# A change to a kernel

A Trainium2 kernel in Tile for eight cores. Each change is traced through the code before it is run; then its result is given, and at the end why.

## The inputs

From the reference program:

~~~python
D_MODEL = 2048
BATCH = 1
SEQ = 256
DEPTH = 1
CHUNK = 64
H_A = 8
DK_A = 128
DV_A = 128
D_A = H_A * DK_A
H_B = 8
DH_B = 128
D_B = H_B * DH_B
N_PAST_CHUNKS = 8
BAND = N_PAST_CHUNKS + 1
REL_FUTURE = CHUNK - 1
REL_PAST = 2 * CHUNK - 1
N_REL = REL_FUTURE + REL_PAST + 1
D_FF = -(-8 * D_MODEL // (3 * 256)) * 256
N_IN = 4 * D_A + 3 * D_B + 2 * D_MODEL
EPS = 1e-6
kernel_name = "hybrid_hgrn2_chunkattn_gated_block"
_drawn_inputs = setup_float32
def setup_float32(seed: int = 0) -> dict:
    key = jax.random.key(0)
    ks = jax.random.split(key, 16)
    f32 = jnp.float32
    def nrm(k, shape, scale):
        return jax.random.normal(k, shape, f32) * scale
    return {
        "x": nrm(ks[0], (BATCH, SEQ, D_MODEL), 1.0),
        "w_in": nrm(ks[1], (DEPTH, D_MODEL, N_IN), D_MODEL ** -0.5),
        "b_gate": nrm(ks[2], (DEPTH, 2 * D_MODEL), 0.02),
        "norm_mix": 1.0 + nrm(ks[3], (DEPTH, D_MODEL), 0.02),
        "norm_ffn": 1.0 + nrm(ks[4], (DEPTH, D_MODEL), 0.02),
        "hgrn_lb_logits": nrm(ks[5], (DEPTH + 1, D_A), 0.5),
        "hgrn_out_gain": 1.0 + nrm(ks[6], (DEPTH, D_A), 0.02),
        "q_gain": 1.0 + nrm(ks[7], (DEPTH, DH_B), 0.02),
        "k_gain": 1.0 + nrm(ks[8], (DEPTH, DH_B), 0.02),
        "rel_bias": nrm(ks[9], (DEPTH, H_B, N_REL), 0.1),
        "w_proj_a": nrm(ks[10], (DEPTH, D_A, D_MODEL), D_A ** -0.5),
        "w_proj_b": nrm(ks[11], (DEPTH, D_B, D_MODEL), D_B ** -0.5),
        "w_out": nrm(ks[12], (DEPTH, D_MODEL, D_MODEL), D_MODEL ** -0.5),
        "w_ffn_in": nrm(ks[13], (DEPTH, D_MODEL, 2 * D_FF), D_MODEL ** -0.5),
        "w_ffn_out": nrm(ks[14], (DEPTH, D_FF, D_MODEL), D_FF ** -0.5),
    }
def setup_float32(seed=0):
    import zlib
    import numpy as np
    out = dict(_drawn_inputs(seed))
    spreads = {}
    factors = {'b_gate': 8.0,
     'norm_mix': 5.508,
     'norm_ffn': 16.623,
     'hgrn_lb_logits': 2.881,
     'hgrn_out_gain': 7.943,
     'q_gain': 8.0,
     'k_gain': 8.0,
     'rel_bias': 24.472}
    for name, (base, spread) in spreads.items():
        noise = np.random.default_rng([zlib.crc32(name.encode()), seed]).standard_normal(out[name].shape)
        drawn = base * np.exp(spread * noise) if base else spread * noise
        out[name] = __import__('jax').numpy.asarray(drawn.astype(out[name].dtype))
    for name, factor in factors.items():
        out[name] = (out[name] * factor).astype(out[name].dtype)
    return out
def setup_inputs():
    return {k: jnp.asarray(v).astype(jnp.bfloat16) for k, v in setup_float32(0).items()}
~~~

## The kernel

This version passes the check below. Parts that the changes do not touch are left out, as marked.

~~~python
import numpy as np
import ml_dtypes
from concourse import bass, mybir
ACT = mybir.ActivationFunctionType
OP = mybir.AluOpType
BF = mybir.dt.bfloat16
F32 = mybir.dt.float32
I32 = mybir.dt.int32
AX = mybir.AxisListType
GROUPS = [list(range(8))]
EIGHT = ("core_a", "core_b", "hbm")
EPS = 1e-6
D = 2048
KT = 16
FH = 704
SYNC = mybir.DependencyInfo(mybir.DependencyClass.Sync, mybir.DependencyReason.DATA)
LEVELS = (128, 64, 32, 16, 8, 4, 2, 1)
C_ID, C_J, C_MASK, C_BLK = 0, 128, 256, 448
def input_shard_spec():
    return {
        "norm_ffn": (None, EIGHT),
        "hgrn_lb_logits": (None, EIGHT),
        "hgrn_out_gain": (None, EIGHT),
        "rel_bias": (None, EIGHT, None),
        "w_proj_a": (None, None, EIGHT),
        "w_proj_b": (None, None, EIGHT),
        "w_out": (None, None, EIGHT),
        "w_ffn_out": (None, None, EIGHT),
    }
def _constants():
    c = np.zeros((128, 576), np.float32)
    c[:, C_ID : C_ID + 128] = np.eye(128)
    c[:, C_J : C_J + 128] = np.eye(128)[::-1]
    s = (np.arange(128) % 32)[:, None]
    t = np.arange(32)[None, :]
    for j, b in enumerate((16, 8, 4, 2, 1)):
        ok = (s // (2 * b) == t // (2 * b)) & (s % (2 * b) < b) & (t % (2 * b) >= b)
        c[:, C_MASK + 32 * j : C_MASK + 32 * j + 32] = ok
    c[:, C_MASK + 160 : C_MASK + 192] = s == t
    c[:, C_BLK : C_BLK + 128] = (np.arange(128)[:, None] // 32) == (np.arange(128)[None, :] // 32)
    return c.astype(ml_dtypes.bfloat16)
def kernel(tc, ins, outs):
    nc = tc.nc
    V, S, P, T, Q = nc.vector, nc.scalar, nc.gpsimd, nc.tensor, nc.sync
    out = outs[0]
    consts = nc.inline_tensor(_constants(), name="consts_tab")
    relx = nc.dram_tensor("relx", [384], BF)
# ... lines 48 to 52 left out
    ):
        def bank(pool=psA):
            return pool.tile([128, 512], F32, name="bank", tag="bank")
        def bankb():
            return bank(psB)
        def tl(shape, dt, name, tag=None):
            return sb.tile(shape, dt, name=name, tag=tag or name)
        cst = tl([128, 576], BF, "cst")
        zid = tl([128, 384], BF, "zid")
        ones = tl([128, 1], BF, "ones")
        ident = cst[:, C_ID : C_ID + 128]
        anti = cst[:, C_J : C_J + 128]
        mask = cst[:, C_MASK : C_MASK + 192]
        blk = cst[:, C_BLK : C_BLK + 128]
        w_fq = tl([128, 2, KT, 128], BF, "w_fq", "s_fq")
        w_qk = tl([128, KT, 256], BF, "w_qk", "s_b")
        w_ig = tl([128, KT, 256], BF, "w_ig", "s_ig")
        w_v = tl([128, 1, KT, 128], BF, "w_v")
        w_g = tl([128, KT, 512], BF, "w_g", "s_g")
        w_pa = tl([128, 8, 256], BF, "w_pa")
        w_pb = tl([128, 8, 256], BF, "w_pb")
        w_o = tl([128, KT, 256], BF, "w_o")
        w_fhi = tl([128, KT, 2, 320], BF, "w_fhi")
        w_half = tl([128, KT, 2, 64], BF, "w_half", "s_half")
        w_flo = tl([128, KT, 2, 384], BF, "w_flo")
        x_own = tl([128, 2, 256], BF, "x_own")
        x_sb = tl([128, 2, D], BF, "x_sb", "s_x")
        hT = tl([128, KT, 256], BF, "hT", "s_h")
        rmix = tl([16, 128], BF, "rmix")
        rows = tl([16, 128], BF, "rows")
        gmix = tl([128, 16], F32, "gmix")
        cols = tl([128, 16], F32, "cols")
        onesf = tl([128, 256], F32, "onesf")
# ... lines 86 to 89 left out
        V.memset(ones[:], 1.0)
        V.memset(zid[:], 0.0)
        def rpow(dst, src):
            P.tensor_scalar(dst, src, EPS, None, OP.add)
            P.tensor_tensor(dst, dst, mhalf[:, 0 : src.shape[-1]], OP.pow)
        snd = [tl([128, 8, 2, 128], BF, "snd_qk", "s_y"), tl([128, 8, 2, 128], BF, "snd_ig", "s_yB")]
        for t in snd:
            V.memset(t[:], 0.0)
        order = []
        depth = [4]
        def load(dst, src, after=None):
            n = depth[0]
            i = Q.dma_start(out=dst, in_=src).ins
            for dep in ([order[-n].name] if len(order) >= n else []) + ([after.name] if after else []):
                tc.add_manual_dep(i, dep, SYNC, reason="load order")
            order.append(i)
            return i
        Q.dma_start(out=rmix[:], in_=ins["norm_mix"][0, :].rearrange("(k p) -> k p", p=128))
        Q.dma_start(out=cst[:, 0:128], in_=consts[:, 0:128])
        for h in range(2):
            for c in range(2):
                Q.dma_start(out=x_sb[:, h, 1024 * c : 1024 * c + 1024], in_=ins["x"][0, 128 * h : 128 * h + 128, 1024 * c : 1024 * c + 1024])
        tc.keep_in_program_order(S.preload_act_table_set("exp_and_others"))
        P.dma_start(out=rows[6:8], in_=ins["hgrn_lb_logits"][:, :])
        P.dma_start(out=rows[8:9], in_=ins["q_gain"][:, :])
        P.dma_start(out=rows[9:10], in_=ins["k_gain"][:, :])
        P.dma_start(out=rows[0:2], in_=ins["norm_ffn"][0, :].rearrange("(k p) -> k p", p=128))
        pid_q = nc.sync.partition_id()
        pid_p = nc.gpsimd.partition_id()
        slot_s = (nc.scalar.partition_id() % 4) * 2
        slot_v = (nc.vector.partition_id() % 4) * 2
        from_v = nc.vector.partition_id() // 2
        rel_row = tl([1, 384], BF, "rel_row")
        gain_bc = tl([128, 128], BF, "gain_bc")
        for j in range(2):
            P.dma_start(
                out=rows[2 + 2 * j : 4 + 2 * j],
                in_=ins["b_gate"][0, bass.ds(pid_p * 256 + D * j, 256)].rearrange("(k p) -> k p", p=128),
            )
        P.dma_start(out=rel_row[:, 64:255], in_=ins["rel_bias"][0, :, :])
        P.dma_start(out=cst[:, 128:576], in_=consts[:, 128:576])
        P.dma_start(out=gain_bc[:], in_=ins["hgrn_out_gain"][0, :].partition_broadcast(128))
        wi = ins["w_in"][0].rearrange("(k p) n -> p k n", p=128)
        def load_heads(dst, ty, ks, after=None):
            for k in ks:
                load(dst[:, k : k + 4], wi[:, k : k + 4, bass.ds(pid_q * 128 + 1024 * ty, 128)], after)
                after = None
        def load_pair(dst, c0):
            for k in range(0, KT, 4):
                load(dst[:, k : k + 4], wi[:, k : k + 4, bass.ds(pid_q * 256 + c0, 256)])
        def load_gates(j, ks, after=None):
            for k in ks:
                load(
                    w_g[:, k : k + 4, 256 * j : 256 * j + 256],
                    wi[:, k : k + 4, bass.ds(pid_q * 256 + 7168 + D * j, 256)],
                    after,
                )
                after = None
        K4 = range(0, KT, 4)
        load_pair(w_qk, 4096)
        load_heads(w_fq[:, 0], 1, K4)
        load_heads(w_fq[:, 1], 0, K4[:2])
        def load_proj():
            for w, nm in ((w_pb, "w_proj_b"), (w_pa, "w_proj_a")):
                for k in range(0, 8, 4):
                    load(w[:, k : k + 4], ins[nm][0].rearrange("(k p) n -> p k n", p=128)[:, k : k + 4])
        def load_out(after):
            for k in range(0, KT, 4):
                load(w_o[:, k : k + 4], ins["w_out"][0].rearrange("(k p) n -> p k n", p=128)[:, k : k + 4], after if k == 0 else None)
        wf = ins["w_ffn_in"][0].rearrange("(r e p) n -> p e r n", e=2, p=128)
        def load_ffn(hi, ks, after):
            t, c0, w = (w_fhi, 384, 320) if hi else (w_flo, 0, 384)
            n = ks.step
            for k in ks:
                for u in range(2):
                    load(t[:, k : k + n, u], wf[:, k // 8, k % 8 : k % 8 + n, bass.ds(pid_q * FH + 5632 * u + c0, w)], after)
                    after = None
        pc = bankb()
        T.matmul(pc[:, 0:16], rmix[:], ident[0:16, 0:16], start=True, stop=True)
        V.tensor_copy(gmix[:], pc[:, 0:16])
        ss = tl([128, 2], F32, "ss")
        rstd = tl([128, 2], F32, "rstd")
        junk = tl([128, D], BF, "junk", "s_E")
        diag = tl([128, 256], F32, "diag")
        R = tl([128, 256], F32, "R")
        hbg = tl([128, 4], F32, "hbg")
        lb = tl([128, 8], F32, "lb")
        qk = tl([128, 1], F32, "qk")
        G = tl([128, 256], BF, "G")
        c1, c2, c4, nc4 = (lb[:, i : i + 1] for i in (2, 3, 4, 5))
        def square(h):
            S.activation(junk[:], x_sb[:, h], ACT.Square, scale=D**-0.5, accum_out=ss[:, h : h + 1])
        for h in range(2):
            if h == 0:
                square(0)
            for g4 in range(4):
                pt = bank()
                for j in range(4):
                    k = 4 * g4 + j
                    T.matmul(pt[:, 128 * j : 128 * j + 128], x_sb[:, h, 128 * k : 128 * k + 128], ident, start=True, stop=True)
                if h == 1 and g4 % 2 == 1:
                    for j in range(4):
                        k = 4 * g4 + j
                        S.activation(hT[:, k, 128 * h : 128 * h + 128], pt[:, 128 * j : 128 * j + 128], ACT.Copy, scale=gmix[:, k : k + 1])
                else:
                    V.tensor_tensor(
                        hT[:, 4 * g4 : 4 * g4 + 4, 128 * h : 128 * h + 128],
                        pt[:].rearrange("p (k t) -> p k t", k=4),
                        gmix[:, 4 * g4 : 4 * g4 + 4].unsqueeze(2).to_broadcast([128, 4, 128]),
                        OP.mult,
                    )
        square(1)
        V.tensor_copy(zid[:, 128:256], ident)
        trow = tl([1, 128], BF, "trow")
        srow = tl([1, 128], BF, "srow")
# ... lines 205 to 207 left out
        V.memset(srow[:, 64:128], -1e30)
        V.tensor_copy(rel_row[:, 0:64], rel_row[:, 64:65].to_broadcast([1, 64]))
        V.tensor_copy(rel_row[:, 255:384], rel_row[:, 254:255].to_broadcast([1, 129]))
        rpow(rstd[:], ss[:])
        for h in range(2):
            V.tensor_scalar(diag[:, 128 * h : 128 * h + 128], ident, rstd[:, h : h + 1], None, OP.mult)
        P.dma_start(out=relx[:].rearrange("(o n) -> o n", o=1), in_=rel_row[:])
        def tables():
            T.matmul(pc[:, 16:32], rows[:], ident[0:16, 0:16], start=True, stop=True)
            V.tensor_copy(cols[:], pc[:, 16:32])
            V.tensor_tensor(lb[:, 0:1], cols[:, 7:8], cols[:, 6:7], OP.subtract)
            S.activation(lb[:, 0:1], lb[:, 0:1], ACT.Exp)
            V.tensor_tensor(qk[:], cols[:, 8:9], cols[:, 9:10], OP.mult)
            V.tensor_scalar(hbg[:], cols[:, 2:6], 0.5, None, OP.mult)
            V.tensor_scalar(lb[:, 0:1], lb[:, 0:1], 1.0, None, OP.add)
            V.tensor_scalar(qk[:], qk[:], 128.0**-0.5, None, OP.mult)
            V.reciprocal(lb[:, 1:2], lb[:, 0:1])
            V.tensor_scalar(lb[:, 2:3], lb[:, 1:2], 0.5, 0.5, OP.mult, OP.add)
            V.tensor_scalar(lb[:, 3:4], lb[:, 1:2], -0.5, 0.5, OP.mult, OP.add)
            V.tensor_scalar(lb[:, 4:5], lb[:, 1:2], -0.25, 0.25, OP.mult, OP.add)
            V.tensor_scalar(lb[:, 5:6], lb[:, 1:2], 0.25, -0.25, OP.mult, OP.add)
        def scale_rows():
            pR = bankb()
            for h in range(2):
                w = slice(128 * h, 128 * h + 128)
                T.matmul(pR[:, w], onesf[:, 0:128], diag[:, w], start=True, stop=True)
            S.copy(R[:], pR[:, 0:256])
        xfq = tl([128, 2, 256], F32, "xfq")
        th = tl([128, 2, 256], F32, "th")
        lf = tl([128, 256], F32, "lf")
        b = tl([128, 256], F32, "b")
        k_ = tl([128, 256], BF, "k_")
        q_ = tl([128, 256], BF, "q_")
        d = tl([128, 8, 256], F32, "d", "s_x")
        E_ = tl([128, 8, 256], BF, "E", "s_E")
        qke = tl([128, 16, 256], BF, "qke", "s_qk")
        qe, ke = qke[:, 0:8], qke[:, 8:16]
        natB = tl([128, 2, 256], BF, "natB")
        natI = tl([128, 2, 256], BF, "natI")
        natV = tl([128, 256], BF, "natV")
        def sides(ap, B):
            v = ap.rearrange("p (n w) -> p n w", w=2 * B)
            return v[:, :, 0:B], v[:, :, B : 2 * B]
        def level_diff(ls, p1, p2):
            for l in ls:
                B = LEVELS[l]
                bl, br = sides(b[:], B)
                dl, dr = sides(d[:, l], B)
                mid = bl[:, :, B - 1 : B].to_broadcast([128, 128 // B, B])
                (P if B in p1 else V).tensor_tensor(dl, mid, bl, OP.subtract)
                (P if B in p2 else V).tensor_tensor(dr, br, mid, OP.subtract)
        def level_mult(l0, l1):
            n = l1 - l0
            V.tensor_tensor(ke[:, l0:l1], E_[:, l0:l1], k_[:].unsqueeze(1).to_broadcast([128, n, 256]), OP.mult)
            V.tensor_tensor(qe[:, l0:l1], E_[:, l0:l1], q_[:].unsqueeze(1).to_broadcast([128, n, 256]), OP.mult)
        def project(w):
            p = [bank() for _ in range(2)]
            n = w.shape[-1]
            for k in range(KT):
                for h in range(2):
                    T.matmul(p[h][:, 0:n], hT[:, k, 128 * h : 128 * h + 128], w[:, k], start=k == 0, stop=k == KT - 1)
                if k % 4 == 3 and k < KT - 1:
                    yield
            result["nat"] = p
        def hgrn_front():
            V.tensor_tensor(xfq[:, 0], pfq[0][:, 0:256], R[:], OP.mult)
            S.activation(th[:, 0], xfq[:, 0], ACT.Tanh, scale=0.5)
            S.preload_act_table_set("natural_log_exp_and_others")
            S.activation(lf[:], th[:, 0], ACT.Ln, bias=c1, scale=c2)
            V.tensor_scalar(k_[:], th[:, 0], nc4, c4, OP.mult, OP.add)
        def hgrn_scan():
            V.tensor_tensor_scan(b[:], onesf[:], lf[:], 0.0, OP.mult, OP.add)
            level_diff(range(0, 3), (32,), (32,))
            S.preload_act_table_set("exp_and_others")
            S.activation(E_[:, 0:3], d[:, 0:3], ACT.Exp)
            V.tensor_tensor(xfq[:, 1], pfq[1][:, 0:256], R[:], OP.mult)
            S.activation(th[:, 1], xfq[:, 1], ACT.Tanh, scale=0.5)
        def hgrn_front2():
            level_diff(range(3, 8), (16, 4), (8, 2))
            V.scalar_tensor_tensor(q_[:], th[:, 1], 1.0, xfq[:, 1], OP.add, OP.mult)
            S.activation(E_[:, 3:6], d[:, 3:6], ACT.Exp)
            S.activation(E_[:, 6:8], d[:, 6:8], ACT.Exp)
        def hgrn_mid():
            for l, B in enumerate(LEVELS[:3]):
                el, er = sides(E_[:, l], B)
                V.tensor_tensor(sides(ke[:, l], B)[0], el, sides(k_[:], B)[0], OP.mult)
                V.tensor_tensor(sides(qe[:, l], B)[1], er, sides(q_[:], B)[1], OP.mult)
            level_mult(3, 6)
        anchors = {}
        result = {}
        def attention():
            s4 = tl([128, 4], F32, "s4")
            r4 = tl([128, 4], F32, "r4")
            jk = tl([128, 128], BF, "jk")
            for c in range(2):
                S.activation(jk[:], natB[:, 0, 128 * c : 128 * c + 128], ACT.Square, scale=128**-0.5, accum_out=s4[:, c : c + 1])
            kk = tl([128, 2, 128], F32, "kk")
            V.scalar_tensor_tensor(kk[:].rearrange("p h c -> p (h c)"), natB[:, 1], 1.0 / 128, natB[:, 1], OP.mult, OP.mult)
            V.reduce_sum(s4[:, 2:4], kk[:], axis=AX.X)
            rpow(r4[:], s4[:])
            yield
            qn = tl([128, 4, 128], BF, "qn")
            pt = bankb()
            for c in (2, 3, 0, 1):
                V.tensor_scalar(qn[:, c], natB[:, c // 2, 128 * (c % 2) : 128 * (c % 2) + 128], r4[:, c : c + 1], None, OP.mult)
                T.matmul(pt[:, 128 * c : 128 * c + 128], qn[:, c], ident, start=True, stop=True)
            yield
            qT = tl([128, 256], BF, "qT")
            kT = tl([128, 256], BF, "kT")
            S.copy(kT[:], pt[:, 256:512])
            S.activation(qT[:], pt[:, 0:256], ACT.Copy, scale=qk[:])
            yield
            sc = bankb()
            for h, j in ((0, 0), (1, 0), (1, 1)):
                o = sc[:, 128 * (h + j) : 128 * (h + j) + 128]
                T.matmul(o, G[:, 0:128] if j == h else G[:, 128:256], anti, start=True, stop=False)
                if j == h:
                    T.matmul(o, trow[:], srow[:], start=False, stop=False)
                T.matmul(o, qT[:, 128 * h : 128 * h + 128], kT[:, 128 * j : 128 * j + 128], start=False, stop=True)
            yield
            mx = [tl([128, 1], F32, f"mx{h}") for h in range(2)]
            sm = [tl([128, 1], F32, f"sm{h}") for h in range(2)]
            pr = [tl([128, 128 + 128 * h], BF, f"pr{h}") for h in range(2)]
            ws = [slice(0, 128), slice(128, 384)]
            for h in range(2):
                V.reduce_max(mx[h][:], sc[:, ws[h]], axis=AX.X)
                V.tensor_scalar(mx[h][:], mx[h][:], -1.0, None, OP.mult)
                S.activation(pr[h][:], sc[:, ws[h]], ACT.Exp, bias=mx[h][:], accum_out=sm[h][:])
            yield
            for h in range(2):
                V.reciprocal(sm[h][:], sm[h][:])
            for h in range(2):
                V.tensor_scalar(pr[h][:], pr[h][:], sm[h][:], None, OP.mult)
            pp = bankb()
            for c in range(3):
                T.matmul(pp[:, 128 * c : 128 * c + 128], pr[0][:] if c == 0 else pr[1][:, 128 * c - 128 : 128 * c], ident, start=True, stop=True)
            pT = tl([128, 384], BF, "pT")
            S.copy(pT[:], pp[:, 0:384])
            yield
            po = bankb()
            T.matmul(po[:, 0:128], natV[:, 0:128], pT[:, 0:128], start=True, stop=True)
            T.matmul(po[:, 128:256], natV[:, 0:128], pT[:, 128:256], start=True, stop=False)
            T.matmul(po[:, 128:256], natV[:, 128:256], pT[:, 256:384], start=False, stop=True)
            ys = tl([128, 256], BF, "ysB")
            anchors["yB"] = S.activation(ys[:], po[:, 0:256], ACT.Copy, scale=0.5).ins
            result["yB"] = ys
        sc_a = bankb()
        V.memset(sc_a[:, 0:256], 0.0)
        def hgrn_scores():
            sc = sc_a
            sd = bankb()
            T.matmul(sd[:, 384:512], ke[:, 0, 0:128], qe[:, 0, 128:256], start=True, stop=True)
            for h in range(2):
                t0 = 128 * h
                T.matmul(sc[0:64, t0 + 64 : t0 + 128], ke[:, 1, t0 : t0 + 64], qe[:, 1, t0 + 64 : t0 + 128], start=True, stop=True)
                for m in range(2):
                    s0 = t0 + 64 * m
                    T.matmul(sc[64 * m : 64 * m + 32, s0 + 32 : s0 + 64], ke[:, 2, s0 : s0 + 32], qe[:, 2, s0 + 32 : s0 + 64], start=True, stop=True)
            for h in range(2):
                for m in range(4):
                    w = slice(128 * h + 32 * m, 128 * h + 32 * m + 32)
                    for j in range(6):
                        kk = ke[:, 3 + j, w] if j < 5 else k_[:, w]
                        qq = qe[:, 3 + j, w] if j < 5 else q_[:, w]
                        c = 192 * h + 32 * j
                        T.matmul(sd[32 * m : 32 * m + 32, c : c + 32], kk, qq, start=True, stop=True)
            xT = tl([128, 128], BF, "xT")
            S.copy(xT[:], sd[:, 384:512])
            yield
            mk = tl([128, 2, 6, 32], F32, "mk")
            V.tensor_tensor(
                mk[:],
                sd[:, 0:384].rearrange("p (h j t) -> p h j t", h=2, j=6),
                mask.rearrange("p (j t) -> p j t", j=6).unsqueeze(1).to_broadcast([128, 2, 6, 32]),
                OP.mult,
            )
            red = tl([128, 2, 32], F32, "red")
            V.reduce_sum(red[:], mk[:].rearrange("p h j t -> p h t j"), axis=AX.X)
            yield
            ex = tl([128, 2, 4, 32], F32, "ex")
            for h in range(2):
                V.tensor_tensor(ex[:, h], red[:, h].unsqueeze(1).to_broadcast([128, 4, 32]), blk.rearrange("p (m t) -> p m t", m=4), OP.mult)
            sT = tl([128, 2, 128], BF, "sT")
            V.tensor_tensor(sT[:], ex[:].rearrange("p h m t -> p h (m t)"), sc[:, 0:256].rearrange("p (h t) -> p h t", h=2), OP.add)
            result["xT"], result["sT"] = xT, sT
        def hgrn_out():
            xT, sT = result["xT"], result["sT"]
            po = bankb()
            T.matmul(po[:, 0:128], sT[:, 0], natI[:, 0, 0:128], start=True, stop=True)
            T.matmul(po[:, 128:256], xT[:], natI[:, 0, 0:128], start=True, stop=False)
            T.matmul(po[:, 128:256], sT[:, 1], natI[:, 0, 128:256], start=False, stop=True)
            so = tl([128, 4], F32, "so")
            jk = tl([128, 128], BF, "jk2")
            ya = tl([128, 2, 128], BF, "ya")
            for h in range(2):
                S.activation(jk[:], po[:, 128 * h : 128 * h + 128], ACT.Square, scale=128**-0.5, accum_out=so[:, h : h + 1])
            rpow(so[:, 2:4], so[:, 0:2])
            yield
            gg = result["gg"]
            py = bankb()
            for h in range(2):
                V.scalar_tensor_tensor(ya[:, h], po[:, 128 * h : 128 * h + 128], so[:, 2 + h : 3 + h], gg[:, h], OP.mult, OP.mult)
                T.matmul(py[:, 128 * h : 128 * h + 128], ya[:, h], ident, start=True, stop=True)
            ys = tl([128, 256], BF, "ysA")
            anchors["yA"] = S.activation(ys[:], py[:, 0:256], ACT.Copy, scale=0.25).ins
            result["yA"] = ys
        def gate_a():
            gg = tl([128, 2, 128], F32, "gg")
            gv = natI[:, 1].rearrange("p (h c) -> p h c", h=2)
            S.activation(gg[:], gv, ACT.Tanh, scale=0.5)
            V.scalar_tensor_tensor(gg[:], gg[:], 1.0, gv, OP.add, OP.mult)
            V.tensor_tensor(gg[:], gg[:], gain_bc[:].unsqueeze(1).to_broadcast([128, 2, 128]), OP.mult)
            result["gg"] = gg
        def gates():
            eg = tl([128, 4, 256], F32, "eg", "s_eg")
            result["eg"] = eg
            for c in range(4):
                pg = bank()
                for k in range(KT):
                    T.matmul(pg[:, 0:256], w_g[:, k, 128 * c : 128 * c + 128], hT[:, k], start=k == 0, stop=k == KT - 1)
                    if k % 8 == 7 and k < KT - 1:
                        yield
                xg = tl([128, 256], F32, f"xg{c}", ("xfq", "th")[c % 2])
                V.tensor_tensor(xg[:], pg[:, 0:256], R[:], OP.mult)
                S.activation(eg[:, c], xg[:], ACT.Tanh, bias=hbg[:, c : c + 1], scale=0.5)
                yield
        def warm(n):
            p = bank()
            for _ in range(n):
                T.matmul(p[:, 0:384], ident, zid[:], start=True, stop=True)
        def run(gen, n):
            for _ in range(n):
                next(gen, None)
        rcv = [tl([128, 8, 2, 128], BF, "rcv_qk", "s_half"), tl([128, 8, 2, 128], BF, "rcv_ig", "s_eg")]
        pqk, pig, pv = project(w_qk), project(w_ig), project(w_v[:, 0])
        att, scores = attention(), hgrn_scores()
        with tc.collective(replica_groups=GROUPS, shared_outs=[t[:] for t in rcv], sems=2) as cc0:
            sems0 = list(cc0.sems)
            def swap(i, dst):
                p = result["nat"]
                pv = [t[:, 0:256].rearrange("p (a c) -> p a c", a=2) for t in p]
                S.activation(snd[i][:, bass.ds(slot_s, 2), 0], pv[0], ACT.Copy, scale=rstd[:, 0:1])
                anchors[f"s{i}"] = V.tensor_scalar(snd[i][:, bass.ds(slot_v, 2), 1], pv[1], rstd[:, 1:2], None, OP.mult).ins
                inc = cc0.remote_dma_broadcast_einops(rcv[i][:], snd[i][:], remote_sem=sems0[i], rearrange="R p S h f -> S p R h f")
                cc0.wait_inc(sems0[i], inc, acquire=[rcv[i][:]])
            def unpack(i, dst):
                V.tensor_copy(
                    dst[:].rearrange("p (z o) hf -> p z o hf", o=1),
                    rcv[i][:].rearrange("p (z s) h f -> p z s (h f)", z=2)[:, :, bass.ds(from_v, 1)],
                )
            def heads(i, z):
                for k in range(KT):
                    T.matmul(pfq[i][:, 0:256], w_fq[:, i, k], hT[:, k], start=k == 0, stop=k == KT - 1)
                    if z and k == 3:
                        z()
            run(pqk, 4)
            swap(0, natB)
            P.tensor_copy(x_own[:], x_sb[:, :, bass.ds(pid_p * 256, 256)])
            P.dma_start(out=G[:], in_=bass.AP(relx, 0, [[1, 128], [1, 256]]))
            load_heads(w_fq[:, 1], 0, K4[2:], anchors["s0"])
            load_pair(w_ig, 2048)
            load_heads(w_v[:, 0], 6, K4)
            load_gates(0, K4[:2])
            pfq = [bank() for _ in range(2)]
            tables()
            heads(0, scale_rows)
            hgrn_front()
            unpack(0, natB)
            run(att, 1)
            heads(1, None)
            hgrn_scan()
            run(pig, 2)
            run(att, 1)
            hgrn_front2()
            run(att, 1)
            run(pig, 2)
            hgrn_mid()
            swap(1, natI)
            level_mult(6, 8)
            load_gates(0, K4[2:], anchors["s1"])
            load_gates(1, K4)
            load_proj()
            load_out(None)
            run(att, 1)
            run(scores, 1)
            run(att, 1)
            run(pv, 4)
            for h in range(2):
                S.activation(natV[:, 128 * h : 128 * h + 128], result["nat"][h][:, 0:128], ACT.Copy, scale=rstd[:, h : h + 1])
            run(scores, 2)
        V.tensor_copy(
            natI[:].rearrange("p (z o) hf -> p z o hf", o=1),
            rcv[1][:].rearrange("p (z s) h f -> p z s (h f)", z=2)[:, :, bass.ds(from_v, 1)],
        )
        yA = tl([128, 8, 256], BF, "yA", "s_y")
        yB = tl([128, 8, 256], BF, "yB", "s_yB")
# ... lines 504 to 507 left out
        def proj(h, c):
            w = slice(128 * h, 128 * h + 128)
            pm = bank()
            for i, wt, y in ((1, w_pb, yB), (0, w_pa, yA)):
                o = pm[:, 128 * i : 128 * i + 128]
                for k in range(8):
                    T.matmul(o, wt[:, k, 128 * c : 128 * c + 128], y[:, k, w], start=k == 0, stop=k == 7)
            m2 = tl([128, 2, 128], F32, f"m2{c}")
            V.scalar_tensor_tensor(m2[:], result["eg"][:, c::2, w], 1.0, pm[:, 0:256].rearrange("p (i t) -> p i t", i=2), OP.add, OP.mult)
            ms = tl([128, 128], BF, f"ms{h}{c}")
            anchors[f"m{h}{c}"] = V.tensor_tensor(ms[:], m2[:, 0], m2[:, 1], OP.add).ins
            return ms
        w2lo = tl([128, 8, 3, 256], BF, "w2lo", "s_b")
        w2hi = tl([128, 8, 2, 256], BF, "w2hi", "s_fq")
        w2h = tl([128, 4, 256], BF, "w2h", "s_ig")
        shared = [t[:] for t in (yA, yB, sAll)]
        shared += [m[:, c] for m in mAll for c in range(2)]
        shared += [gAll[:, c, :, 128 * h : 128 * h + 128] for h in range(2) for c in range(2)]
        with tc.collective(replica_groups=GROUPS, shared_outs=shared, sems=11) as cc:
            sems = list(cc.sems)
            def gather(dst, src, pat="R p f -> S p R f"):
                sem = sems.pop(0)
                inc = cc.remote_dma_broadcast_einops(dst, src, remote_sem=sem, repeat=pat)
                cc.wait_inc(sem, inc, acquire=[dst])
            PAT3 = "R p c f -> S p R c f"
            ga, out_a = gates(), hgrn_out()
            run(ga, 2)
            run(att, 1)
            run(out_a, 1)
            gate_a()
            run(ga, 1)
            run(att, 1)
            gather(yB[:], result["yB"][:])
            run(ga, 1)
            run(out_a, 1)
            gather(yA[:], result["yA"][:])
            run(ga, 8)
            load_ffn(True, K4[:1], None)
            for h in range(2):
                for c in range(2):
                    gather(mAll[h][:, c], proj(h, c)[:])
            load_ffn(True, K4[1:2], anchors["m01"])
            def wout(h):
                gx = tl([128, 2, 128], BF, f"gx{h}")
                px = []
                for e in range(2):
                    px.append(bank())
                    o = px[e][:, 0:128]
                    T.matmul(o, x_own[:, h, 128 * e : 128 * e + 128], ident, start=True, stop=False)
                    for c in range(2):
                        for r in range(8):
                            T.matmul(o, w_o[:, 2 * r + c, 128 * e : 128 * e + 128], mAll[h][:, c, r], start=False, stop=c * r == 7)
                    anchors[f"g{h}"] = V.tensor_scalar(gx[:, e], o, cols[:, e : e + 1], None, OP.mult).ins
                    gather(gAll[:, e, :, 128 * h : 128 * h + 128], gx[:, e])
                return px
            def norm_out(h, px):
                sq = tl([128, 2, 128], BF, f"sq{h}")
                for e in range(2):
                    S.activation(sq[:, e], px[e][:, 0:128], ACT.Square)
                    V.tensor_copy(x1b[h][:, e], px[e][:, 0:128])
                for e in range(2):
                    T.matmul(pq[0:1, 128 * h : 128 * h + 128], ones[:, 0:1], sq[:, e], start=e == 0, stop=e == 1)
# ... lines 570 to 592 left out
        with tc.collective(replica_groups=GROUPS, shared_outs=shared2, sems=7) as cc:
# ... lines 594 to 597 left out
            def scale_a():
                pq = bankb()
                for h in range(2):
                    T.matmul(pq[:, h : h + 1], sAll[:, 128 * h : 128 * h + 128], onesf[0:8, 0:1], start=True, stop=True)
                V.tensor_scalar(s2[:, 0:2], pq[:, 0:2], 1.0 / D, None, OP.mult)
                rpow(s2[:, 2:4], s2[:, 0:2])
                for h in range(2):
                    V.tensor_scalar(diag2[:, 128 * h : 128 * h + 128], ident, s2[:, 2 + h : 3 + h], None, OP.mult)
            def scale_b():
                pb = bankb()
                T.matmul(pb[:, 0:256], onesf[:, 0:128], diag2[:], start=True, stop=True)
                S.copy(rb[:], pb[:, 0:256])
# ... lines 610 to 628 left out
            def ffn_lo(j):
                pgu = [bankb(), bankb()] if j % 2 == 0 else [bank(), bank()]
                for u in range(2):
                    for k in range(KT):
                        T.matmul(pgu[u][:, 0:256], w_flo[:, k, u, 128 * j : 128 * j + 128], gAll[:, k // 8, k % 8], start=k == 0, stop=k == KT - 1)
                return pgu
            def glu(dst, gv, uv, n):
                z = tl([128, 256], F32, "z")
                V.tensor_tensor(z[0:n], gv, rb[0:n], OP.mult)
                ez = tl([128, 256], F32, "ez")
                S.activation(ez[0:n], z[0:n], ACT.Tanh, scale=0.5)
                zu = tl([128, 256], F32, "zu")
                V.scalar_tensor_tensor(zu[0:n], uv, 0.5, rb[0:n], OP.mult, OP.mult)
                V.tensor_tensor(zu[0:n], zu[0:n], z[0:n], OP.mult)
                V.scalar_tensor_tensor(dst, ez[0:n], 1.0, zu[0:n], OP.add, OP.mult)
# ... lines 644 to 688 left out
~~~

## The check

Each version is built for the chip and then run in the instruction-level simulator with its race detector on. The run must end, and the outputs must be finite and agree with the reference within bounds. A version can fail by a data race, a semaphore race, a deadlock, NaN or inf, wrong values, a read of memory that it has not written, or a refusal by the build. The simulator fills memory that was never written with NaN and refuses most reads of bytes that still belong to an earlier tile. Tile gives a tile its slot at its first write; tiles of one tag take their slots in the order in which the code first writes them, while other ready work may be reordered; a deadlock over slots is found when the kernel is built.

## Change 1, to the kernel above

~~~diff
--- before.py
+++ after.py
@@ -64,10 +64,9 @@
         anti = cst[:, C_J : C_J + 128]
         mask = cst[:, C_MASK : C_MASK + 192]
         blk = cst[:, C_BLK : C_BLK + 128]
-        w_fq = tl([128, 2, KT, 128], BF, "w_fq", "s_fq")
-        w_qk = tl([128, KT, 256], BF, "w_qk", "s_b")
+        w_f = tl([128, KT, 128], BF, "w_f", "s_f")
+        w_x = tl([128, KT, 512], BF, "w_x", "s_b")
         w_ig = tl([128, KT, 256], BF, "w_ig", "s_ig")
-        w_v = tl([128, 1, KT, 128], BF, "w_v")
         w_g = tl([128, KT, 512], BF, "w_g", "s_g")
         w_pa = tl([128, 8, 256], BF, "w_pa")
         w_pb = tl([128, 8, 256], BF, "w_pb")
@@ -106,9 +105,6 @@
             return i
         Q.dma_start(out=rmix[:], in_=ins["norm_mix"][0, :].rearrange("(k p) -> k p", p=128))
         Q.dma_start(out=cst[:, 0:128], in_=consts[:, 0:128])
-        for h in range(2):
-            for c in range(2):
-                Q.dma_start(out=x_sb[:, h, 1024 * c : 1024 * c + 1024], in_=ins["x"][0, 128 * h : 128 * h + 128, 1024 * c : 1024 * c + 1024])
         tc.keep_in_program_order(S.preload_act_table_set("exp_and_others"))
         P.dma_start(out=rows[6:8], in_=ins["hgrn_lb_logits"][:, :])
         P.dma_start(out=rows[8:9], in_=ins["q_gain"][:, :])
@@ -116,9 +112,9 @@
         P.dma_start(out=rows[0:2], in_=ins["norm_ffn"][0, :].rearrange("(k p) -> k p", p=128))
         pid_q = nc.sync.partition_id()
         pid_p = nc.gpsimd.partition_id()
-        slot_s = (nc.scalar.partition_id() % 4) * 2
-        slot_v = (nc.vector.partition_id() % 4) * 2
-        from_v = nc.vector.partition_id() // 2
+        pid_s = nc.scalar.partition_id()
+        pid_v = nc.vector.partition_id()
+        col_q = (pid_q * 512 + 4096) % 7168
         rel_row = tl([1, 384], BF, "rel_row")
         gain_bc = tl([128, 128], BF, "gain_bc")
         for j in range(2):
@@ -130,13 +126,17 @@
         P.dma_start(out=cst[:, 128:576], in_=consts[:, 128:576])
         P.dma_start(out=gain_bc[:], in_=ins["hgrn_out_gain"][0, :].partition_broadcast(128))
         wi = ins["w_in"][0].rearrange("(k p) n -> p k n", p=128)
-        def load_heads(dst, ty, ks, after=None):
-            for k in ks:
-                load(dst[:, k : k + 4], wi[:, k : k + 4, bass.ds(pid_q * 128 + 1024 * ty, 128)], after)
-                after = None
-        def load_pair(dst, c0):
+        xv = ins["x"][0].rearrange("(h p) d -> p h d", p=128)
+        for c in range(4):
+            load(x_sb[:, :, 512 * c : 512 * c + 512], xv[:, :, 512 * c : 512 * c + 512])
+            load(w_x[:, 2 * c : 2 * c + 2], wi[:, 2 * c : 2 * c + 2, bass.ds(col_q, 512)])
+        for k in range(8, KT, 2):
+            load(w_x[:, k : k + 2], wi[:, k : k + 2, bass.ds(col_q, 512)])
+        for k in range(0, KT, 4):
+            load(w_f[:, k : k + 4], wi[:, k : k + 4, bass.ds(pid_q * 128 + 1024, 128)])
+        def load_ig(after):
             for k in range(0, KT, 4):
-                load(dst[:, k : k + 4], wi[:, k : k + 4, bass.ds(pid_q * 256 + c0, 256)])
+                load(w_ig[:, k : k + 4], wi[:, k : k + 4, bass.ds(pid_q * 256 + 2048, 256)], after if k == 0 else None)
         def load_gates(j, ks, after=None):
             for k in ks:
                 load(
@@ -146,9 +146,6 @@
                 )
                 after = None
         K4 = range(0, KT, 4)
-        load_pair(w_qk, 4096)
-        load_heads(w_fq[:, 0], 1, K4)
-        load_heads(w_fq[:, 1], 0, K4[:2])
         def load_proj():
             for w, nm in ((w_pb, "w_proj_b"), (w_pa, "w_proj_a")):
                 for k in range(0, 8, 4):
@@ -164,9 +161,15 @@
                 for u in range(2):
                     load(t[:, k : k + n, u], wf[:, k // 8, k % 8 : k % 8 + n, bass.ds(pid_q * FH + 5632 * u + c0, w)], after)
                     after = None
+        def warm(n):
+            p = bank()
+            for _ in range(n):
+                T.matmul(p[:, 0:384], zid[:, 0:128], zid[:], start=True, stop=True)
+        warm(8)
         pc = bankb()
         T.matmul(pc[:, 0:16], rmix[:], ident[0:16, 0:16], start=True, stop=True)
         V.tensor_copy(gmix[:], pc[:, 0:16])
+        ss8 = tl([128, 8], F32, "ss8")
         ss = tl([128, 2], F32, "ss")
         rstd = tl([128, 2], F32, "rstd")
         junk = tl([128, D], BF, "junk", "s_E")
@@ -177,28 +180,27 @@
         qk = tl([128, 1], F32, "qk")
         G = tl([128, 256], BF, "G")
         c1, c2, c4, nc4 = (lb[:, i : i + 1] for i in (2, 3, 4, 5))
-        def square(h):
-            S.activation(junk[:], x_sb[:, h], ACT.Square, scale=D**-0.5, accum_out=ss[:, h : h + 1])
-        for h in range(2):
-            if h == 0:
-                square(0)
-            for g4 in range(4):
-                pt = bank()
+        px = [bank() for _ in range(2)]
+        def project_x(ks):
+            for k in ks:
+                for h in range(2):
+                    T.matmul(px[h][:], hT[:, k, 128 * h : 128 * h + 128], w_x[:, k], start=k == 0, stop=k == KT - 1)
+        for c in range(4):
+            for h in range(2):
+                pt = bankb()
                 for j in range(4):
-                    k = 4 * g4 + j
+                    k = 4 * c + j
                     T.matmul(pt[:, 128 * j : 128 * j + 128], x_sb[:, h, 128 * k : 128 * k + 128], ident, start=True, stop=True)
-                if h == 1 and g4 % 2 == 1:
-                    for j in range(4):
-                        k = 4 * g4 + j
-                        S.activation(hT[:, k, 128 * h : 128 * h + 128], pt[:, 128 * j : 128 * j + 128], ACT.Copy, scale=gmix[:, k : k + 1])
-                else:
-                    V.tensor_tensor(
-                        hT[:, 4 * g4 : 4 * g4 + 4, 128 * h : 128 * h + 128],
-                        pt[:].rearrange("p (k t) -> p k t", k=4),
-                        gmix[:, 4 * g4 : 4 * g4 + 4].unsqueeze(2).to_broadcast([128, 4, 128]),
-                        OP.mult,
-                    )
-        square(1)
+                V.tensor_tensor(
+                    hT[:, 4 * c : 4 * c + 4, 128 * h : 128 * h + 128],
+                    pt[:].rearrange("p (k t) -> p k t", k=4),
+                    gmix[:, 4 * c : 4 * c + 4].unsqueeze(2).to_broadcast([128, 4, 128]),
+                    OP.mult,
+                )
+                i = 4 * h + c
+                S.activation(junk[:, 512 * c : 512 * c + 512], x_sb[:, h, 512 * c : 512 * c + 512], ACT.Square, scale=D**-0.5, accum_out=ss8[:, i : i + 1])
+            project_x((2 * c, 2 * c + 1))
+        V.reduce_sum(ss[:], ss8[:].rearrange("p (h c) -> p h c", h=2), axis=AX.X)
         V.tensor_copy(zid[:, 128:256], ident)
         trow = tl([1, 128], BF, "trow")
         srow = tl([1, 128], BF, "srow")
@@ -232,8 +234,10 @@
                 w = slice(128 * h, 128 * h + 128)
                 T.matmul(pR[:, w], onesf[:, 0:128], diag[:, w], start=True, stop=True)
             S.copy(R[:], pR[:, 0:256])
-        xfq = tl([128, 2, 256], F32, "xfq")
-        th = tl([128, 2, 256], F32, "th")
+        project_x(range(8, KT))
+        xf = tl([128, 256], F32, "xf")
+        th = tl([128, 256], F32, "th")
+        thq = tl([128, 256], F32, "thq")
         lf = tl([128, 256], F32, "lf")
         b = tl([128, 256], F32, "b")
         k_ = tl([128, 256], BF, "k_")
@@ -245,6 +249,7 @@
         natB = tl([128, 2, 256], BF, "natB")
         natI = tl([128, 2, 256], BF, "natI")
         natV = tl([128, 256], BF, "natV")
+        natQ = tl([128, 256], BF, "natQ")
         def sides(ap, B):
             v = ap.rearrange("p (n w) -> p n w", w=2 * B)
             return v[:, :, 0:B], v[:, :, B : 2 * B]
@@ -270,21 +275,24 @@
                     yield
             result["nat"] = p
         def hgrn_front():
-            V.tensor_tensor(xfq[:, 0], pfq[0][:, 0:256], R[:], OP.mult)
-            S.activation(th[:, 0], xfq[:, 0], ACT.Tanh, scale=0.5)
+            V.tensor_tensor(xf[:], pf[:, 0:256], R[:], OP.mult)
+            S.activation(th[:], xf[:], ACT.Tanh, scale=0.5)
             S.preload_act_table_set("natural_log_exp_and_others")
-            S.activation(lf[:], th[:, 0], ACT.Ln, bias=c1, scale=c2)
-            V.tensor_scalar(k_[:], th[:, 0], nc4, c4, OP.mult, OP.add)
+            S.activation(lf[:], th[:], ACT.Ln, bias=c1, scale=c2)
+            S.preload_act_table_set("exp_and_others")
+            V.tensor_scalar(k_[:], th[:], nc4, c4, OP.mult, OP.add)
         def hgrn_scan():
             V.tensor_tensor_scan(b[:], onesf[:], lf[:], 0.0, OP.mult, OP.add)
             level_diff(range(0, 3), (32,), (32,))
-            S.preload_act_table_set("exp_and_others")
             S.activation(E_[:, 0:3], d[:, 0:3], ACT.Exp)
-            V.tensor_tensor(xfq[:, 1], pfq[1][:, 0:256], R[:], OP.mult)
-            S.activation(th[:, 1], xfq[:, 1], ACT.Tanh, scale=0.5)
+        def hgrn_q():
+            pq = result["pq"] = bankb()
+            for h in range(2):
+                T.matmul(pq[:, 128 * h : 128 * h + 128], natQ[:, 128 * h : 128 * h + 128], ident, start=True, stop=True)
+            S.activation(thq[:], pq[:, 0:256], ACT.Tanh, scale=0.5)
         def hgrn_front2():
             level_diff(range(3, 8), (16, 4), (8, 2))
-            V.scalar_tensor_tensor(q_[:], th[:, 1], 1.0, xfq[:, 1], OP.add, OP.mult)
+            V.scalar_tensor_tensor(q_[:], thq[:], 1.0, result["pq"][:, 0:256], OP.add, OP.mult)
             S.activation(E_[:, 3:6], d[:, 3:6], ACT.Exp)
             S.activation(E_[:, 6:8], d[:, 6:8], ACT.Exp)
         def hgrn_mid():
@@ -298,12 +306,10 @@
         def attention():
             s4 = tl([128, 4], F32, "s4")
             r4 = tl([128, 4], F32, "r4")
-            jk = tl([128, 128], BF, "jk")
-            for c in range(2):
-                S.activation(jk[:], natB[:, 0, 128 * c : 128 * c + 128], ACT.Square, scale=128**-0.5, accum_out=s4[:, c : c + 1])
-            kk = tl([128, 2, 128], F32, "kk")
-            V.scalar_tensor_tensor(kk[:].rearrange("p h c -> p (h c)"), natB[:, 1], 1.0 / 128, natB[:, 1], OP.mult, OP.mult)
-            V.reduce_sum(s4[:, 2:4], kk[:], axis=AX.X)
+            kk = tl([128, 4, 128], F32, "kk")
+            nb = natB[:].rearrange("p z f -> p (z f)")
+            V.scalar_tensor_tensor(kk[:].rearrange("p h c -> p (h c)"), nb, 1.0 / 128, nb, OP.mult, OP.mult)
+            V.reduce_sum(s4[:], kk[:], axis=AX.X)
             rpow(r4[:], s4[:])
             yield
             qn = tl([128, 4, 128], BF, "qn")
@@ -427,77 +433,70 @@
                     T.matmul(pg[:, 0:256], w_g[:, k, 128 * c : 128 * c + 128], hT[:, k], start=k == 0, stop=k == KT - 1)
                     if k % 8 == 7 and k < KT - 1:
                         yield
-                xg = tl([128, 256], F32, f"xg{c}", ("xfq", "th")[c % 2])
+                xg = tl([128, 256], F32, f"xg{c}", ("xf", "th")[c % 2])
                 V.tensor_tensor(xg[:], pg[:, 0:256], R[:], OP.mult)
                 S.activation(eg[:, c], xg[:], ACT.Tanh, bias=hbg[:, c : c + 1], scale=0.5)
                 yield
-        def warm(n):
-            p = bank()
-            for _ in range(n):
-                T.matmul(p[:, 0:384], ident, zid[:], start=True, stop=True)
         def run(gen, n):
             for _ in range(n):
                 next(gen, None)
         rcv = [tl([128, 8, 2, 128], BF, "rcv_qk", "s_half"), tl([128, 8, 2, 128], BF, "rcv_ig", "s_eg")]
-        pqk, pig, pv = project(w_qk), project(w_ig), project(w_v[:, 0])
+        pig = project(w_ig)
         att, scores = attention(), hgrn_scores()
         with tc.collective(replica_groups=GROUPS, shared_outs=[t[:] for t in rcv], sems=2) as cc0:
             sems0 = list(cc0.sems)
-            def swap(i, dst):
-                p = result["nat"]
-                pv = [t[:, 0:256].rearrange("p (a c) -> p a c", a=2) for t in p]
-                S.activation(snd[i][:, bass.ds(slot_s, 2), 0], pv[0], ACT.Copy, scale=rstd[:, 0:1])
-                anchors[f"s{i}"] = V.tensor_scalar(snd[i][:, bass.ds(slot_v, 2), 1], pv[1], rstd[:, 1:2], None, OP.mult).ins
+            def swap(i, p, n):
+                sp = [(pid_s % 2) * 4, (pid_v % 2) * 4] if n == 4 else [(pid_s % 4) * 2, (pid_v % 4) * 2]
+                pv = [t[:, 0 : 128 * n].rearrange("p (a c) -> p a c", a=n) for t in p]
+                S.activation(snd[i][:, bass.ds(sp[0], n), 0], pv[0], ACT.Copy, scale=rstd[:, 0:1])
+                anchors[f"s{i}"] = V.tensor_scalar(snd[i][:, bass.ds(sp[1], n), 1], pv[1], rstd[:, 1:2], None, OP.mult).ins
                 inc = cc0.remote_dma_broadcast_einops(rcv[i][:], snd[i][:], remote_sem=sems0[i], rearrange="R p S h f -> S p R h f")
                 cc0.wait_inc(sems0[i], inc, acquire=[rcv[i][:]])
-            def unpack(i, dst):
-                V.tensor_copy(
-                    dst[:].rearrange("p (z o) hf -> p z o hf", o=1),
-                    rcv[i][:].rearrange("p (z s) h f -> p z s (h f)", z=2)[:, :, bass.ds(from_v, 1)],
+            def unpack(eng, dst, t, n, pid):
+                eng.tensor_copy(
+                    dst.rearrange("p (z o f) -> p z o f", z=n, o=1),
+                    rcv[0][:].rearrange("p (t s) h f -> p t s (h f)", s=2)[:, t : t + n, bass.ds(pid // 4, 1)],
                 )
-            def heads(i, z):
-                for k in range(KT):
-                    T.matmul(pfq[i][:, 0:256], w_fq[:, i, k], hT[:, k], start=k == 0, stop=k == KT - 1)
-                    if z and k == 3:
-                        z()
-            run(pqk, 4)
-            swap(0, natB)
+            swap(0, px, 4)
             P.tensor_copy(x_own[:], x_sb[:, :, bass.ds(pid_p * 256, 256)])
             P.dma_start(out=G[:], in_=bass.AP(relx, 0, [[1, 128], [1, 256]]))
-            load_heads(w_fq[:, 1], 0, K4[2:], anchors["s0"])
-            load_pair(w_ig, 2048)
-            load_heads(w_v[:, 0], 6, K4)
-            load_gates(0, K4[:2])
-            pfq = [bank() for _ in range(2)]
+            load_ig(anchors["s0"])
+            load_gates(0, K4)
+            pf = bank()
             tables()
-            heads(0, scale_rows)
+            for k in range(KT):
+                T.matmul(pf[:, 0:256], w_f[:, k], hT[:, k], start=k == 0, stop=k == KT - 1)
+                if k == 7:
+                    scale_rows()
             hgrn_front()
-            unpack(0, natB)
+            unpack(V, natB[:].rearrange("p z f -> p (z f)"), 0, 2, pid_v)
             run(att, 1)
-            heads(1, None)
+            unpack(V, natQ[:], 3, 1, pid_v)
+            unpack(P, natV[:], 2, 1, pid_p)
+            run(pig, 2)
+            hgrn_q()
+            run(pig, 2)
             hgrn_scan()
-            run(pig, 2)
+            run(att, 1)
+            swap(1, result["nat"], 2)
             run(att, 1)
             hgrn_front2()
+            ga = gates()
+            run(ga, 1)
             run(att, 1)
-            run(pig, 2)
+            run(ga, 1)
             hgrn_mid()
-            swap(1, natI)
             level_mult(6, 8)
-            load_gates(0, K4[2:], anchors["s1"])
             load_gates(1, K4)
             load_proj()
             load_out(None)
-            run(att, 1)
             run(scores, 1)
             run(att, 1)
-            run(pv, 4)
-            for h in range(2):
-                S.activation(natV[:, 128 * h : 128 * h + 128], result["nat"][h][:, 0:128], ACT.Copy, scale=rstd[:, h : h + 1])
+            run(ga, 1)
             run(scores, 2)
         V.tensor_copy(
             natI[:].rearrange("p (z o) hf -> p z o hf", o=1),
-            rcv[1][:].rearrange("p (z s) h f -> p z s (h f)", z=2)[:, :, bass.ds(from_v, 1)],
+            rcv[1][:].rearrange("p (z s) h f -> p z s (h f)", z=2)[:, :, bass.ds(pid_v // 2, 1)],
         )
         yA = tl([128, 8, 256], BF, "yA", "s_y")
         yB = tl([128, 8, 256], BF, "yB", "s_yB")
@@ -518,8 +517,8 @@
             anchors[f"m{h}{c}"] = V.tensor_tensor(ms[:], m2[:, 0], m2[:, 1], OP.add).ins
             return ms
         w2lo = tl([128, 8, 3, 256], BF, "w2lo", "s_b")
-        w2hi = tl([128, 8, 2, 256], BF, "w2hi", "s_fq")
-        w2h = tl([128, 4, 256], BF, "w2h", "s_ig")
+        w2hi = tl([128, 8, 2, 256], BF, "w2hi", "s_ig")
+        w2h = tl([128, 4, 256], BF, "w2h", "s_f")
         shared = [t[:] for t in (yA, yB, sAll)]
         shared += [m[:, c] for m in mAll for c in range(2)]
         shared += [gAll[:, c, :, 128 * h : 128 * h + 128] for h in range(2) for c in range(2)]
@@ -530,8 +529,8 @@
                 inc = cc.remote_dma_broadcast_einops(dst, src, remote_sem=sem, repeat=pat)
                 cc.wait_inc(sem, inc, acquire=[dst])
             PAT3 = "R p c f -> S p R c f"
-            ga, out_a = gates(), hgrn_out()
-            run(ga, 2)
+            out_a = hgrn_out()
+            run(ga, 1)
             run(att, 1)
             run(out_a, 1)
             gate_a()
~~~

### Trace

1. The hunks, in order.
 - Weights: `w_fq`, `w_qk`, `w_v` become `w_f` (tag `s_f`) and the 512-wide `w_x` (tag `s_b`).
 - The four direct `x` DMAs are replaced by `load` calls interleaved with `w_x`; `col_q`, `pid_s`, `pid_v` replace the slot names.
 - `warm` moves up, multiplies zeros, and runs 8 times on a psA bank.
 - The transposes use `bankb()`; `px` holds two psA banks; the sums of squares go through `ss8`.
 - `xfq` becomes `xf`, with `thq` and `natQ` added; `hgrn_q` transposes q into a psB bank.
 - Attention takes its squares on V through a wider `kk`.
 - `swap` and `unpack` carry four heads; `natV` is filled by P from `rcv[0]`.
 - `gates()` starts inside `cc0`.
 - `w2hi` and `w2h` move to `s_ig` and `s_f`.

2. Columns. N_IN is 4096 + 3072 + 4096 = 11264. `col_q = (pid_q * 512 + 4096) % 7168` gives 4096, 4608, 5120, 5632, 6144, 6656, 0, 512 for cores 0 to 7. The old loads put q of attention at 4096, k at 5120, v at 6144 and q of the recurrence at 0. Each pair of cores therefore holds one type, four heads each, and no window crosses 7168 or the tensor's end. The builder must lower a modulus that is not a power of two; no printed line uses one before this, so a small doubt stays.

3. Routing of `swap(0, px, 4)`. Core S fills slots `(S % 2) * 4` to +3, and the rest keep the zeros of `V.memset(t[:], 0.0)`. Core r takes sender 2t + r // 4. `unpack` views rcv as `(t s)` with s=2 and picks `pid // 4`. Core 0 reads senders 0, 2, 4, 6; core 5 reads 1, 3, 5, 7, and sender 3 (odd) filled slots 4 to 7, which include 5. The types t = 0, 1 (natB), 3 (natQ) and 2 (natV) match step 2. For `swap(1)` n=2 gives `(pid % 4) * 2` and `pid_v // 2`, the old values. Routing is right.

4. Is `px` accumulated properly? For c=0 the call is k = 0, 1 and hT holds 0..3; for c=3 it is 6, 7 with hT up to 15. The later `project_x(range(8, KT))` ends with stop at 15. Every w_x slice is loaded above: pairs 0 to 6 in the c loop, 8 to 14 after. Each `px[h][:]` is 512 fp32, one whole bank, and the two groups sit in separate banks, so no `first_mm` clears the other's bits, which the Trainium skill's PSUM page warns about.

5. Norm. Column `i = 4 * h + c` of `ss8` receives one partial sum with scale D^-0.5; the reduction over `(h c)` along c yields the mean square per h. All eight columns are written before `V.reduce_sum(ss[:]`. `junk` slices are written and not read. Closed by that reduce line.

6. `warm(8)` reads `zid[:, 0:128]` and `zid[:]`; both were set by `V.memset(zid[:], 0.0)` earlier. The later copy into columns 128:256 is a tracked write after read. Columns 0:128 stay zero. The bank has no reader and is free after its last matmul.

7. Recurrence q. natQ is token-major and already scaled by rstd at send. `T.matmul(pq, natQ_h, ident)` gives natQ_h transposed, feature by token, so pq equals the old `xfq[:, 1]` apart from bf16 rounding. Then `q_` = (thq + 1) * pq: one input in PSUM and one in SBUF, legal on V. The two matmuls cover columns 0:256, all that is read. `hgrn_q` runs after `unpack(V, natQ[:], 3, 1, pid_v)`.

8. Attention. `kk` index c = 2z + h agrees with `natB[:, c // 2, 128 * (c % 2)...]`. natV is (h f), token half by head, as `natV[:, 0:128]` expects. P reads only rcv (SBUF) and writes SBUF, so it does not touch PSUM. rstd is applied once, in `swap`.

9. Generators. `project` yields at k = 3, 7, 11, so four runs finish `pig`, and `result["nat"]` is set before `swap(1, ...)`. `att` runs in cc0: squares, pt, kT/qT, sc, exp, which makes five; the remaining two come in cc. `scores` gets 1 + 2 = 3 runs. `gates` needs 8 runs and gets 3 in cc0 and then 1, 1, 1 and 8. `load_gates(0, K4)` precedes its c=0 and c=1; `load_gates(1, K4)` precedes c=2.

10. PSUM slots; the pool sizes are in left-out lines. Is there a cycle even with two banks in psB? pc is released by `tables()`, which needs no later bank. sc_a stays held. pq is released by the `q_` instruction, which needs thq, not pt; pt can follow. sc is released by exp without sd. In psA, px is freed by `swap(0)`, pf by `hgrn_front`, the pig banks by `swap(1)`, and each pg by its xg. None waits on a later bank of its own pool. Two suffice.

11. SBUF. `s_b` grows from 12288 to 16384 bytes; `s_fq` (8192) goes and `s_f` (4096) comes; `w_v` gives back 4096. xf, th and thq save 1024 against xfq and th; kk adds 1024, natQ 512, ss8 a little, and jk returns 256. The net is about 4 KiB less. w2hi (8192) fits `s_ig`, w2h (2048) fits `s_f`. Their loads are in left-out lines, but w_f and w_ig are last read in `cc0`.

12. The tag `s_eg`: `rcv_ig` and `eg` share it. The second `run(ga, 1)` now issues `S.activation(eg[:, c], ...)` in cc0, while rcv[1] is still read later by `V.tensor_copy(natI...)`, after the block. Can eg overwrite rcv[1]? No: eg takes its slot only after all of rcv[1]'s accessors, and rcv_ig is the earlier first write. Does that make a cycle? The natI copy needs the arrival of swap(1), which needs pig, w_ig and rstd. None needs eg. Work held behind eg is xg0 (tag `xf`), then xg2, then later pg banks, all needed only after natI. The remaining runs in cc0 (hgrn_mid, scores, exp) read no eg. So the copy can go first while eg's activation waits. Only an exit of `tc.collective` that waits for every instruction inside it would close a cycle; no printed line shows such a wait, and the Trainium skill does not say.

13. Other tags. `d` on `s_x` waits for the x_own copy; E on `s_E` waits for the squares; yA on `s_y` waits for the send of snd_qk. xg0 on `xf` follows the front's tanh, and xg1 on `th` follows `k_`. None depends on its successor.

14. Cross-core and queue order. P waits for rcv[0] to fill natV; every core's swap(0) precedes that and needs nothing from a peer's second swap. `load_ig(anchors["s0"])` waits on a V instruction whose w_x loads were issued earlier on Q. Each semaphore of `sems0` serves one swap, as before.

15. Tables. The set load moves from `hgrn_scan` to just after Ln, and tanh and exp share `exp_and_others`, as the Trainium skill's ScalarE page lists. Moving it changes no value.

16. Weighing. No certain fault was found. The riskiest access is eg's first write in rcv_ig's slot; it closes because `V.tensor_copy(natI...)` depends on nothing that reads eg. The remaining doubts are a collective exit that waits on eg, and the modulus by 7168. The forecast is a pass.

Verdict before the run: it passes the check (chance of passing: 66 in 100).

### Result

The version deadlocked.

~~~text
concourse.bass_interp.DeadlockException: Deadlock detected!
Tile eg_463 (needed by I-492, InstActivation from kernel.py::438) is waiting for a slot of tag 's_eg' of pool 'sb' (bufs=1); all of that tag's slots are held by rcv_ig_318.
If the tiles on a line above must be live at the same time, raise bufs= for their tag or give some of them another tag.
Core 0, ins I-572, InstTensorCopy from kernel.py::381 deadlocked waiting for instruction I-492, InstActivation from kernel.py::438 to start in instruction I-572
Core 0, ins I-581, InstActivation from kernel.py::341 deadlocked waiting for instruction I-572, InstTensorCopy from kernel.py::381 to start in instruction I-581
Core 0, ins I-582, InstTensorReduce from kernel.py::339 deadlocked waiting for instruction I-581, InstActivation from kernel.py::341 to complete in instruction I-582
Core 0, ins I-583, InstTensorScalarPtr from kernel.py::340 deadlocked waiting for instruction I-582, InstTensorReduce from kernel.py::339 to complete in instruction I-583
Core 0, ins I-584, InstActivation from kernel.py::341 deadlocked waiting for instruction I-582, InstTensorReduce from kernel.py::339 to complete in instruction I-584
Core 0, ins I-584, InstActivation from kernel.py::341 deadlocked waiting for instruction I-583, InstTensorScalarPtr from kernel.py::340 to complete in instruction I-584
Core 0, ins I-584, InstActivation from kernel.py::341 deadlocked waiting for instruction I-581, InstActivation from kernel.py::341 to start in instruction I-584
Core 0, ins I-595, InstTensorTensor from kernel.py::384 deadlocked waiting for instruction I-572, InstTensorCopy from kernel.py::381 to complete in instruction I-595
Core 0, ins I-595, InstTensorTensor from kernel.py::384 deadlocked waiting for instruction I-583, InstTensorScalarPtr from kernel.py::340 to start in instruction I-595
Core 0, ins I-597, InstTensorReduce from kernel.py::391 deadl
~~~

## Trying a fix

The message (cut at I-597) says `eg_463`, written by the activation I-492, wants tag `s_eg`, which `rcv_ig_318` holds. Its last reader is the `natI` copy on V after `cc0`. `run(ga, 1)` after the fourth `run(att, 1)` puts that write into `cc0`. On S, `S.copy(xT[:]...)` (I-572) stays behind I-492; on V, the `mk` product I-595 waits for I-572, and the `natI` copy is queued later still. So `eg` waits for the copy and the copy for `eg`; step 12 wrongly let the copy go first. `rcv_ig` and `eg` need separate slots. Tag `w_fhi` is idle then: its one printed loader, `load_ffn(True, ...)`, is first called after the copy. A new tag would cost 4096 bytes; moving the gates back would undo the overlap.

~~~diff
--- before.py
+++ after.py
@@ -441,5 +441,5 @@
             for _ in range(n):
                 next(gen, None)
-        rcv = [tl([128, 8, 2, 128], BF, "rcv_qk", "s_half"), tl([128, 8, 2, 128], BF, "rcv_ig", "s_eg")]
+        rcv = [tl([128, 8, 2, 128], BF, "rcv_qk", "s_half"), tl([128, 8, 2, 128], BF, "rcv_ig", "w_fhi")]
         pig = project(w_ig)
         att, scores = attention(), hgrn_scores()
~~~

With `s_eg` used by `eg` alone, I-492 starts once `xg0` exists and the S queue moves on. `rcv_ig` needs 4096 bytes of a 20480-byte slot, so no space is added. The first `w_fhi` load waits for the `natI` copy, which precedes it in the code. Risks are an earlier `w_fhi` write in left-out lines, unlikely, and a PSUM bank cycle or wrong values that the deadlock hid. A pass is more likely than not. Chance of passing: 77 in 100.

The patched version passed the check.

The run confirms that, with the first write of `eg` in `cc0`, different slots for `eg` and `rcv_ig` remove the deadlock, and that the slot of `w_fhi` is free for `rcv_ig`. It was run in the simulator, not on a chip. It does not show that two banks in psB would do. The patch cures the fault and keeps the early gates. It gives up one freedom: the first `w_fhi` load must now wait for the natI copy. That no left-out line writes `w_fhi` earlier was presumed.

## Why change 1 failed

The deciding rule comes from the message: each of these engines starts its instructions in the order shown, so a slot wait also holds what is queued behind the waiting write. The message is cut before it reaches the natI copy; that the copy stands behind I-595 on V is read from the order of the code. With `bufs=1`, the last reader of the old tile must not stand behind that write, through data or through any engine's queue.

Before the change `gates()` was first run in `cc`, after the natI copy, so the copy was already ahead of the first write of `eg` and the shared tag was safe.

On a chip. The build stops while the instructions are being ordered, so no program exists and nothing reaches a chip.

The trace in hindsight. Step 12 reached the right tag and then closed it: "So the copy can go first while eg's activation waits." It followed only data and slots: "(hgrn_mid, scores, exp) read no eg". It listed what reads `eg` and the tiles and banks held behind it, "all needed only after natI", but not what is queued behind its write on ScalarE, so that list is incomplete. The Trainium skill's PSUM page states that the ScalarE and VectorE queues are strict FIFO. The step's doubt about the collective's exit is not what the printed links show.

Step 16 repeats the error: "depends on nothing that reads eg" omits engine order. Step 10 makes the same omission with "sc is released by exp without sd": the exps stand on ScalarE behind the `xT` copy, which reads `sd`. With two banks in psB, `sc_a` and `sc` would hold both while `sd` waited, so "Two suffice" is false. The pass of the patched version shows only that the pool's real size, in a left-out line, was enough. Step 11's byte sums hold on a recount.

To carry over. When a change moves the first write of a tile ahead of the last read of another tile on the same one-slot tag, and the engines start their instructions in a fixed order as here, follow the writer's engine queue and the last reader's engine queue as well as the data: anything queued behind the slot wait that the last reader's engine must first get past closes a cycle.
